# A change to a kernel

A Trainium2 kernel in raw Bass. Each change is traced through the code before it is run; then its result is given, and at the end why.

## The inputs

From the reference program:

~~~python
D_MODEL = 1024
BATCH = 1
SEQ = 512
DEPTH = 1
DEC_BATCH = 8
DEC_SEQ = 4
PAST_LEN = 4096
PAGE_SIZE = 128
HG_HEADS = 8
HG_DK = 128
HG_DV = 128
HG_WIDTH = HG_HEADS * HG_DK
HG_CHUNK = 64
SC_WIDTH = 1024
CONV_W = 3
N_GROUPS = 4
EXPERTS_PER_GROUP = 8
N_EXPERTS = N_GROUPS * EXPERTS_PER_GROUP
TOP_K = 2
D_EXPERT = 256
PLE_DIM = 256
EPS = 1e-6
IN_SIZES = (HG_WIDTH, HG_WIDTH, HG_WIDTH, HG_WIDTH, SC_WIDTH, SC_WIDTH, SC_WIDTH, D_MODEL, D_MODEL)
IN_COLS = 4 * HG_WIDTH + 3 * SC_WIDTH + 2 * D_MODEL
kernel_name = 'hgrn2_shortconv_hiermoe_ple_decode_step'
_drawn_inputs = setup_inputs
def setup_inputs(seed: int = 0) -> dict:
    key = jax.random.key(seed)
    ks = jax.random.split(key, 32)
    nrm = lambda k, shape, s=1.0: jax.random.normal(k, shape, jnp.float32) * s
    gain = lambda k, shape: 1.0 + 0.01 * jax.random.normal(k, shape, jnp.float32)
    return {
        'x_prompt': nrm(ks[0], (BATCH, SEQ, D_MODEL)),
        'x_sample': nrm(ks[1], (DEC_BATCH, DEC_SEQ, D_MODEL)),
        'state_hgrn': nrm(ks[2], (DEPTH, DEC_BATCH, HG_HEADS, HG_DK, HG_DV), 0.5),
        'state_conv': nrm(ks[3], (DEPTH, DEC_BATCH, CONV_W - 1, SC_WIDTH)),
        'p_prompt': nrm(ks[4], (DEPTH, BATCH, SEQ, PLE_DIM)),
        'p_sample': nrm(ks[5], (DEPTH, DEC_BATCH, DEC_SEQ, PLE_DIM)),
        'g_mix': gain(ks[6], (DEPTH, D_MODEL)),
        'w_in': nrm(ks[7], (DEPTH, D_MODEL, IN_COLS), D_MODEL ** -0.5),
        'hg_lower': nrm(ks[8], (DEPTH, HG_WIDTH)),
        'g_hg_out': gain(ks[9], (DEPTH, HG_WIDTH)),
        'w_br_a': nrm(ks[10], (DEPTH, HG_WIDTH, D_MODEL), HG_WIDTH ** -0.5),
        'w_conv': nrm(ks[11], (DEPTH, CONV_W, SC_WIDTH), CONV_W ** -0.5),
        'w_br_b': nrm(ks[12], (DEPTH, SC_WIDTH, D_MODEL), SC_WIDTH ** -0.5),
        'w_out': nrm(ks[13], (DEPTH, D_MODEL, D_MODEL), D_MODEL ** -0.5),
        'g_ffn': gain(ks[14], (DEPTH, D_MODEL)),
        'w_router_group': nrm(ks[15], (DEPTH, D_MODEL, N_GROUPS), D_MODEL ** -0.5),
        'b_router_group': nrm(ks[16], (DEPTH, N_GROUPS), 0.01),
        'w_router_expert': nrm(ks[17], (DEPTH, D_MODEL, N_EXPERTS), D_MODEL ** -0.5),
        'b_router_expert': nrm(ks[18], (DEPTH, N_EXPERTS), 0.01),
        'w_gate': nrm(ks[19], (DEPTH, N_EXPERTS, D_MODEL, D_EXPERT), D_MODEL ** -0.5),
        'w_up': nrm(ks[20], (DEPTH, N_EXPERTS, D_MODEL, D_EXPERT), D_MODEL ** -0.5),
        'w_down': nrm(ks[21], (DEPTH, N_EXPERTS, D_EXPERT, D_MODEL), D_EXPERT ** -0.5),
        'g_ple': gain(ks[22], (DEPTH, D_MODEL)),
        'w_ple_gate': nrm(ks[23], (DEPTH, D_MODEL, D_MODEL), D_MODEL ** -0.5),
        'w_ple_proj': nrm(ks[24], (DEPTH, PLE_DIM, D_MODEL), PLE_DIM ** -0.5),
        'g_final': gain(ks[25], (D_MODEL,)),
    }
def setup_inputs(seed=0):
    import zlib
    import numpy as np
    out = dict(_drawn_inputs(seed))
    spreads = {}
    factors = {'g_hg_out': 21.247,
     'b_router_expert': 9.715,
     'g_ple': 64.0,
     'g_final': 31.052,
     'g_ffn': 5.115,
     'b_router_group': 8.0}
    for name, (base, spread) in spreads.items():
        noise = np.random.default_rng([zlib.crc32(name.encode()), seed]).standard_normal(out[name].shape)
        drawn = base * np.exp(spread * noise) if base else spread * noise
        out[name] = __import__('jax').numpy.asarray(drawn.astype(out[name].dtype))
    for name, factor in factors.items():
        out[name] = (out[name] * factor).astype(out[name].dtype)
    return out
~~~

## The kernel

This version passes the check below. Parts that the changes do not touch are left out, as marked.

~~~python
from contextlib import ExitStack
import numpy as np
import concourse.bass as bass
from concourse import mybir
F32 = mybir.dt.float32
I32 = mybir.dt.int32
U32 = mybir.dt.uint32
U8 = mybir.dt.uint8
ALU = mybir.AluOpType
ACT = mybir.ActivationFunctionType
AX = mybir.AxisListType
P = 128
D = 1024
KT = D // P
TP = 512
NB, TB = 8, 4
TS = NB * TB
T = TP + TS
HF = T // 2
TOK = [128, 128, 128, 128, TS]
NT = len(TOK)
NH, DK = 8, 128
GH = 4
NC = TP // P
LEV = 7
NE, NG, EG = 32, 4, 8
DE = 256
PLE = 256
EPS = 1e-6
CAP = 128
RANKS = 640
FAR = 1 << 20
UW = 2 + TP + NB * (TB + 2)
COL = dict(q=0, fg=1024, v=2048, og=3072, cb=4096, cc=5120, ch=6144, ga=7168, gb=8192)
MIX = [("hT", KT * T), ("X", GH * T), ("cum", GH * T), ("Q", GH * T), ("V", NT * 512), ("Kl", GH * T),
# ... lines 36 to 70 left out
TILE_KINDS = {"xT", "fg", "q", "v", "cc", "ch", "cb", "stat", "og", "gb", "yb", "ga", "ya"}
class Count:
    def __init__(self, by=1):
        self.n, self.by = 0, by
# ... lines 75 to 77 left out
def layer(nc, a, o):
# ... lines 79 to 125 left out
    with ExitStack() as ctx:
        def sb(name, shape, dt=F32):
            return ctx.enter_context(nc.sbuf_tensor(name, shape, dt))
        def sem(name):
            return ctx.enter_context(nc.semaphore(name))
        W = sb("weights", [P, 2, KT, 512])
        arena = sb("arena", [P, sum(s for _, s in MIX)])
        R, at = {}, 0
# ... lines 134 to 137 left out
        def area(off, size):
            return arena[:, off:off + size]
        hT = R["hT"].rearrange("p (k t) -> p k t", k=KT)
        X, cum, Q, A, qc, Kl = (R[k].rearrange("p (h t) -> p h t", h=GH) for k in ("X", "cum", "Q", "A", "qc", "Kl"))
        Ql = R["Ql"].rearrange("p (h t) -> p h t", h=GH)
        V = R["V"].rearrange("p (n d) -> p n d", n=NT)
        ktT = R["ktT"][:, 0:2048].rearrange("p (h c d) -> p h c d", h=GH, c=NC)
        ktTs = R["ktT"][:, 2048:2560].rearrange("p (h d) -> p h d", h=GH)
        U = R["U"].rearrange("p (j t) -> p j t", j=GH)
        SG = R["U"][:, 0:GH * T].rearrange("p (j t) -> p j t", j=GH)
        C, oT, m = (R[k].rearrange("p (k t) -> p k t", k=KT) for k in ("C", "oT", "m"))
        S = R["S"].rearrange("p (c d) -> p c d", c=NC)
        S0 = R["S0"].rearrange("p (s b d) -> p s b d", s=2, b=NB)
        Vb = R["Vb"].rearrange("p (b d) -> p b d", b=NB)
        tmp = R["tmp"].rearrange("p (s t) -> p s t", s=2)
        xt = area(R["C@"], NT * D).rearrange("p (n d) -> p n d", n=NT)
        cs = area(R["m@"], D)
        tab0 = area(R["m@"] + D, 640).bitcast(I32)
        ident = sb("ident", [P, P])
        ones = sb("ones", [P, P])
        lmask = sb("level_masks", [P, LEV, 256], U8)
        smask = sb("sample_masks", [TS, 2, 16], U8)
        small = sb("small_consts", [P, 64])
        bmask, iota, tokno = small[:, 0:8], small[:, 8:40], small[:, 40:45]
        keep = sb("scan_keep", [P, TS])
        rows = area(R["m@"] + D + 640, P)[0:48, :]
        gain = sb("gain_cols", [P, 48])
        cst = sb("conv_hist", [P, KT, 16])
        ul = sb("conv_tail", [P, KT, 18])
        ss = sb("sum_sq", [P, NT])
        rs = sb("rstd", [P, NT])
        El = sb("exp_last", [P, GH, NC + NB])
        eps = sb("eps", [P, 2])
        tails = area(R["tmp@"], D)
        ew = [area(i * 6144, 6144) for i in range(2)]
        wgu = [e[:, 0:4096].rearrange("p (k n) -> p k n", k=KT) for e in ew]
        wdn = [e[:, 4096:6144].rearrange("p (k n) -> p k n", k=2) for e in ew]
        at = R["V@"] + NT * 512
# ... lines 176 to 180 left out
        xg = [area(at + i * D, D) for i in range(2)]
        xgT = [area(at + (2 + i) * D, D).rearrange("p (k t) -> p k t", k=KT) for i in range(2)]
# ... lines 183 to 185 left out
        sg = [area(at + i * 256, 256) for i in range(2)]
        hid = [area(at + (2 + i) * 256, 256) for i in range(2)]
        hidT = [area(at + (4 + i) * 256, 256).rearrange("p (k t) -> p k t", k=2) for i in range(2)]
        at += 6 * 256
        yo = [area(at + i * D, D) for i in range(2)]
# ... lines 191 to 193 left out
        at = R["m@"]
        pt = area(at, NT * PLE).rearrange("p (n d) -> p n d", n=NT)
        pT = area(at + NT * PLE, 2 * T).rearrange("p (k t) -> p k t", k=2)
        at = R["S@"]
# ... lines 198 to 202 left out
        M = area(at, NT * NE).rearrange("p (t e) -> p t e", t=NT)
# ... lines 204 to 207 left out
        at = R["hT@"] + 2 * 6144
        lg = area(at, 36)
        rb = area(at + 36, 36)
        g8, sel, rf = area(at + 72, 8), area(at + 80, 8), area(at + 88, 16)
        top = area(at + 104, 16).rearrange("p (k n) -> p k n", k=2)
        topi = area(at + 120, 16).bitcast(U32).rearrange("p (k n) -> p k n", k=2)
        oh = area(at + 136, 2 * NE).rearrange("p (k e) -> p k e", k=2)
        junk = area(at + 200, NE)
        slot = area(at + 232, 2 * NT).bitcast(I32).rearrange("p (t k) -> p t k", k=2)
        rec = area(at + 242, 8 * NT).bitcast(I32).rearrange("p (t k c) -> p t k c", t=NT, k=2)
        gidx = [area(at + 282 + i, 1).bitcast(I32) for i in range(2)]
        sidx = [area(at + 284 + i, 1).bitcast(I32) for i in range(2)]
        tri = area(at + 286, P)
        assert at + 286 + P <= R["V@"] + NT * 512
        ps = ctx.enter_context(nc.psum_tensor("ps", [P, 8, 512], F32))
        h2_dram = nc.dram_tensor("h2_rows", [T, D], F32).ap()
        y_dram = nc.dram_tensor("expert_rows", [2 * T, D], F32).ap()
        tab_dram = nc.dram_tensor("route_table", [NE * RANKS, 4], I32).ap()
        tile_ready = [sem(f"tile_ready{p}") for p in range(2)]
        tile_freed = [sem(f"tile_freed{p}") for p in range(2)]
        bank_ready = {b: sem(f"bank_ready{b}") for b in used}
        bank_freed = {b: sem(f"bank_freed{b}") for b in used}
        w_loaded = [sem(f"w_loaded{s}") for s in range(2)]
        x_loaded = [sem(f"x_loaded{t}") for t in range(NT)]
        id_loaded, c_loaded, rows_loaded = sem("ident_loaded"), sem("consts_loaded"), sem("rows_loaded")
        rows_ready, rows_freed = sem("rows_ready"), sem("rows_freed")
        pool_set = sem("pool_set")
        act_step, dve_step, pool_step = sem("act_step"), sem("dve_step"), sem("pool_step")
# ... lines 236 to 281 left out
        with nc.Block() as block:
            @block.sync
            def _(sp):
                sp.dma_start(ident[:, :], a["c_ident"]).then_inc(id_loaded, 16)
                for t in range(NT):
                    src = a["x_prompt"][0, t * P:t * P + P, :] if t < 4 else a["x_sample"].rearrange("b t d -> (b t) d")
                    sp.dma_start(xt[0:TOK[t], t, :], src).then_inc(x_loaded[t], 16)
                for i, (name, r0) in enumerate((("g_mix", 0), ("g_hg_out", 8), ("g_ple", 16))):
                    sp.dma_start(rows[r0:r0 + 8, :], a[name].rearrange("o (r p) -> (o r) p", p=P)).then_inc(rows_loaded, 16)
                sp.dma_start(rows[24:48, :], a["w_conv"].rearrange("o j (r p) -> (o j r) p", p=P)).then_inc(rows_loaded, 16)
                sp.dma_start(cs[0:16, :], a["state_conv"].rearrange("o b j c -> (o b j) c")).then_inc(rows_loaded, 16)
                n_chunk = [0]
                def load_chunk():
                    c = n_chunk[0]
                    n_chunk[0] += 1
                    if c >= 2:
                        last = last_tile[c - 2]
                        sp.wait_ge(tile_ready[last % 2], last // 2 + 1)
                    sp.dma_start(W[:, c % 2], chunks[c][2].rearrange("(k p) n -> p k n", p=P)).then_inc(w_loaded[c % 2], 16)
                load_chunk()
                sp.dma_start(small[:, :], a["c_small"]).then_inc(c_loaded, 16)
                sp.dma_start(lmask[:, :, :], a["c_lmask"]).then_inc(c_loaded, 16)
                sp.dma_start(smask[:, :, :], a["c_smask"]).then_inc(c_loaded, 16)
                load_chunk()
                sp.wait_ge(tab_ready, 1)
                sp.dma_start(tab_dram.rearrange("(p r) c -> p (r c)", p=P), tab0).then_inc(tab_set, 16)
                first_use = {c: min(i for i, e in enumerate(ev) if chunk_of.get(e) == c) for c in range(wo_chunk)}
                for i, (kind, x) in enumerate(ev):
                    if n_chunk[0] < len(chunks) and first_use.get(n_chunk[0] - 1, len(ev)) == i:
                        load_chunk()
                    if kind == "stA":
                        h, s = x, x % 2
                        if h >= 2:
                            sp.wait_ge(s0_out[s], 16 * (h // 2))
                        sp.dma_start(S0[:, s], a["state_hgrn"][0, :, h].rearrange("b k v -> k b v")).then_inc(s0_loaded[s], 16)
                    if kind == "stB":
                        h, s = x, x % 2
                        sp.wait_ge(dve_state, 2 * h + 1)
                        sp.dma_start(o["hgrn_prompt"][0, 0, h], S[:, NC - 1, :]).then_inc(s_out, 16)
                        sp.wait_ge(dve_state, 2 * h + 2)
                        sp.dma_start(o["hgrn_sample"][0, :, h].rearrange("b k v -> k b v"), S0[:, s]).then_inc(s0_out[s], 16)
                    if kind == "cvout":
                        sp.wait_ge(tails_ready, 1)
                        sp.dma_start(o["conv_prompt"][0, 0], tails[0:2, :]).then_inc(tails_out, 16)
                        sp.dma_start(o["conv_sample"][0].rearrange("b j c -> (b j) c"), tails[2:18, :]).then_inc(tails_out, 16)
                while n_chunk[0] < len(chunks):
                    load_chunk()
                for t in range(NT):
                    src = a["x_prompt"][0, t * P:t * P + P, :] if t < 4 else a["x_sample"].rearrange("b t d -> (b t) d")
                    sp.dma_start(x1[0:TOK[t], t, :], src).then_inc(x1_loaded, 16)
                with nc.allow_non_contiguous_dma(reason="router weights"):
                    sp.dma_start(wr[:, :, 0:4], a["w_router_group"][0].rearrange("(k p) n -> p k n", p=P)).then_inc(r_loaded, 16)
                    sp.dma_start(wr[:, :, 4:36], a["w_router_expert"][0].rearrange("(k p) n -> p k n", p=P)).then_inc(r_loaded, 16)
                sp.dma_start(rb[:, 0:4], a["b_router_group"].to_broadcast([P, 4])).then_inc(r_loaded, 16)
                sp.dma_start(rb[:, 4:36], a["b_router_expert"].to_broadcast([P, 32])).then_inc(r_loaded, 16)
                sp.dma_start(tri, a["c_tri"]).then_inc(r_loaded, 16)
                sp.dma_start(gffn, a["g_ffn"].to_broadcast([P, D])).then_inc(r_loaded, 16)
                sp.dma_start(gfin, a["g_final"].unsqueeze(0).to_broadcast([P, D])).then_inc(r_loaded, 16)
                sp.wait_ge(s_out, 16 * NH)
                sp.wait_ge(s0_out[0], 16 * 4)
                sp.wait_ge(s0_out[1], 16 * 4)
                sp.wait_ge(tails_out, 32)
            @block.gpsimd
            def _(pool):
                nc.gpsimd.memset(A, 0.0).then_inc(pool_set, 1)
                nc.gpsimd.memset(tab0, FAR).then_inc(pool_step, 1)
                pool.wait_ge(pool_step, 1)
                nc.gpsimd.memset(tab0.rearrange("p (r c) -> p r c", c=4)[:, :, 2:4], 0).then_inc(tab_ready, 1)
                for kind, x in ev:
                    if kind == "lev":
                        g, l = x
                        if l:
                            full(pool, ("sc", (g, l - 1), 3))
                        else:
                            for h in range(GH):
                                full(pool, ("kT", g, h))
                            full(pool, ("kTs", g))
                        v = lvl(Kl, l)
                        v = v[:, :, 1, :] if len(v.shape) == 4 else v[:, :, :, 1, :]
                        nc.gpsimd.memset(v, 0.0).then_inc(kl_zeroed, 1)
            @block.scalar
            def _(act):
                step, d2a_n = Count(), Count()
                def link(ins):
                    ins.then_inc(act_step, 1)
                    act.wait_ge(act_step, step.next())
# ... lines 368 to 463 left out
                def link(ins):
                    ins.then_inc(dve_step, 1)
                    dve.wait_ge(dve_step, step.next())
# ... lines 467 to 820 left out
        exp_asked, exp_done, m_ready, rank_ready = sem("exp_asked"), sem("exp_done"), sem("chosen_ready"), sem("rank_ready")
        rec_ready, rec_out, tab_in = sem("rec_ready"), sem("rec_out"), sem("table_loaded")
# ... lines 823 to 826 left out
        def load_expert(sp, e, s):
            gate = a["w_gate"][0][bass.ds(e, 1)].rearrange("e (k p) n -> p (e k) n", p=P)
            up = a["w_up"][0][bass.ds(e, 1)].rearrange("e (k p) n -> p (e k) n", p=P)
            sp.dma_start(wgu[s][:, :, 0:DE], gate).then_inc(gu_loaded[s], 16)
            sp.dma_start(wgu[s][:, :, DE:2 * DE], up).then_inc(gu_loaded[s], 16)
        def load_down(sp, e, s):
            down = a["w_down"][0][bass.ds(e, 1)].rearrange("e (k p) n -> p (e k) n", p=P)
            sp.dma_start(wdn[s][:, :, :], down).then_inc(dn_loaded[s], 16)
        with nc.Block() as block:
            @block.sync
            def _(sp):
                for s in range(2):
                    load_expert(sp, s, s)
                    load_down(sp, s, s)
                for t in range(NT):
                    sp.wait_ge(h2_ready, t + 1)
                    sp.dma_start(h2_dram[tok(t), :], h2[t % 2][0:TOK[t], :]).then_inc(h2_out[t % 2], 16)
                sp.wait_ge(rec_out, 16 * 2 * NT)
                sp.dma_start(tb, tab_dram.rearrange("(e r) c -> r e c", r=RANKS)[0:CAP]).then_inc(tab_in, 16)
                sp.wait_ge(h2_out[0], 48)
                sp.wait_ge(h2_out[1], 32)
                sp.wait_ge(tab_in, 16)
                sp.wait_ge(tab_set, 16)
            @block.gpsimd
            def _(pool):
                for i in range(2):
                    nc.gpsimd.memset(xg[i], 0.0).then_inc(xg_zero, 1)
                pool.wait_ge(xg_zero, 2)
                pool.wait_ge(tab_set, 16)
                for t in range(NT):
                    pool.wait_ge(rec_ready, t + 1)
                    for k in range(2):
                        n = TOK[t]
                        nc.gpsimd.indirect_dma_start(
                            out=tab_dram, out_offset=bass.IndirectOffsetOnAxis(ap=slot[0:n, t, k:k + 1], axis=0),
                            in_=rec[0:n, t, k, :], in_offset=None).then_inc(rec_out, 16)
                pool.wait_ge(rec_out, 16 * 2 * NT)
            @block.tensor
            def _(pe):
                mm, tr = nc.tensor.matmul, nc.tensor.transpose
                pe.wait_ge(r_loaded, 7 * 16)
                c0, c1 = wo_chunk, wo_chunk + 1
                for c in (c0, c1):
                    pe.wait_ge(w_loaded[c % 2], 16 * (c // 2 + 1))
                def project(t):
                    n, b = TOK[t], 2 * (t % 2)
                    if t >= 2:
                        pe.wait_ge(x1_ready, t - 1)
                    for k in range(KT):
                        for s, c in enumerate((c0, c1)):
                            ins = mm(ps[0:n, b + s, :], m[:, k, tok(t)], W[:, c % 2, k, :], start=(k == 0), stop=(k == KT - 1))
                    ins.then_inc(wo_ready, 1)
                project(0)
                for t in range(NT):
                    n = TOK[t]
                    if t + 1 < NT:
                        project(t + 1)
                    pe.wait_ge(h2_ready, t + 1)
                    if t:
                        pe.wait_ge(h2t_copied, t)
                    for k in range(KT):
                        ins = tr(ps[:, 4 + k // 4, (k % 4) * P:(k % 4) * P + n], h2[t % 2][0:n, k * P:k * P + P], ident[0:n, 0:n])
                    ins.then_inc(h2t_ready, 1)
                    pe.wait_ge(h2t_copied, t + 1)
                    if t:
                        pe.wait_ge(exp_asked, t)
                    for k in range(KT):
                        ins = mm(ps[0:n, 6, 0:36], h2T[:, k, 0:n], wr[:, k, :], start=(k == 0), stop=(k == KT - 1))
                    ins.then_inc(lg_ready, 1)
                    pe.wait_ge(m_ready, t + 1)
                    for u in range(t):
                        mm(ps[0:n, 7, 0:NE], ones[:, 0:n], M[:, u, :], start=(u == 0), stop=False)
                    mm(ps[0:n, 7, 0:NE], tri[0:n, 0:n], M[0:n, t, :], start=(t == 0), stop=True).then_inc(rank_ready, 1)
            @block.scalar
            def _(act):
                step = Count()
                def link(ins):
                    ins.then_inc(step2["act"], 1)
                    act.wait_ge(step2["act"], step.next())
                def norm(t):
                    n = TOK[t]
                    act.wait_ge(x1_ready, t + 1)
                    if t >= 2:
                        act.wait_ge(h2_out[t % 2], 16 * (t // 2))
                        act.wait_ge(h2t_ready, t - 1)
                    link(nc.scalar.activation(h2[t % 2][0:n, :], x1[0:n, t, :], ACT.Square, accum_out=ss[0:n, t:t + 1]))
                    link(nc.scalar.activation(ss[0:n, t:t + 1], ss[0:n, t:t + 1], ACT.Ln, bias=eps[0:n, 0:1], scale=1.0 / D))
                    nc.scalar.activation(rs[0:n, t:t + 1], ss[0:n, t:t + 1], ACT.Exp, scale=-0.5).then_inc(r_ready, 1)
                norm(0)
                for t in range(NT):
                    n = TOK[t]
                    if t + 1 < NT:
                        norm(t + 1)
                    act.wait_ge(h2t_ready, t + 1)
                    if t:
                        act.wait_ge(lg_ready, t)
                    nc.scalar.activation(h2T[:, :, 0:n], ps[:, 4:6, :].rearrange("p s (k t) -> p (s k) t", k=4)[:, :, 0:n],
                                         ACT.Copy).then_inc(h2t_copied, 1)
                    act.wait_ge(exp_asked, t + 1)
                    link(nc.scalar.activation(g8[0:n, 4:8], lg[0:n, 0:4], ACT.Exp, bias=rf[0:n, 2:3], accum_out=rf[0:n, 0:1]))
                    nc.scalar.activation(rf[0:n, 1:2], top[0:n, 1, 1:2], ACT.Exp, bias=rf[0:n, 3:4]).then_inc(exp_done, 1)
            @block.vector
            def _(dve):
                v = nc.vector
                step = Count()
                def link(ins):
                    ins.then_inc(step2["dve"], 1)
                    dve.wait_ge(step2["dve"], step.next())
                dve.wait_ge(x1_loaded, NT * 16)
                dve.wait_ge(r_loaded, 7 * 16)
                link(v.memset(rec, 0))
                def residual(t):
                    n, b = TOK[t], 2 * (t % 2)
                    dve.wait_ge(wo_ready, t + 1)
                    y = x1[0:n, t, :].rearrange("p (s d) -> p s d", s=2)
                    v.tensor_tensor(y, y, ps[0:n, b:b + 2, :], ALU.add).then_inc(x1_ready, 1)
                residual(0)
                for t in range(NT):
                    n = TOK[t]
                    if t + 1 < NT:
                        residual(t + 1)
                    dve.wait_ge(r_ready, t + 1)
                    v.scalar_tensor_tensor(h2[t % 2][0:n, :], x1[0:n, t, :], rs[0:n, t:t + 1], gffn[0:n, :], ALU.mult,
                                           ALU.mult).then_inc(h2_ready, 1)
                    dve.wait_ge(lg_ready, t + 1)
                    L = lg[0:n, :]
                    link(v.tensor_tensor(L, ps[0:n, 6, 0:36], rb[0:n, :], ALU.add))
                    link(v.memset(g8[0:n, 4:8], -3.0e38))
                    link(v.tensor_copy(g8[0:n, 0:4], L[:, 0:4]))
                    link(v.max(top[0:n, 0, :], g8[0:n, :]))
                    link(v.max_index(topi[0:n, 0, :], top[0:n, 0, :], g8[0:n, :]))
                    link(v.tensor_scalar(rf[0:n, 2:3], top[0:n, 0, 0:1], -1.0, None, ALU.mult))
                    link(v.tensor_copy(rf[0:n, 4:5], topi[0:n, 0, 0:1]))
                    link(v.tensor_scalar(junk[0:n, 0:4], iota[0:n, 0:4], rf[0:n, 4:5], None, ALU.is_equal))
                    link(v.tensor_scalar(sel[0:n, :], L[:, 4:12], junk[0:n, 0:1], None, ALU.mult))
                    for g in range(1, NG):
                        link(v.scalar_tensor_tensor(sel[0:n, :], L[:, 4 + 8 * g:12 + 8 * g], junk[0:n, g:g + 1], sel[0:n, :],
                                                    ALU.mult, ALU.add))
                    link(v.max(top[0:n, 1, :], sel[0:n, :]))
                    link(v.max_index(topi[0:n, 1, :], top[0:n, 1, :], sel[0:n, :]))
                    v.tensor_scalar(rf[0:n, 3:4], top[0:n, 1, 0:1], -1.0, None, ALU.mult).then_inc(exp_asked, 1)
                    link(v.tensor_copy(rf[0:n, 5:7], topi[0:n, 1, 0:2]))
                    for k in range(2):
                        link(v.scalar_tensor_tensor(rf[0:n, 7 + k:8 + k], rf[0:n, 4:5], float(EG), rf[0:n, 5 + k:6 + k],
                                                    ALU.mult, ALU.add))
                        link(v.tensor_scalar(oh[0:n, k, :], iota[0:n, :], rf[0:n, 7 + k:8 + k], None, ALU.is_equal))
                    v.tensor_tensor(M[0:n, t, :], oh[0:n, 0, :], oh[0:n, 1, :], ALU.add).then_inc(m_ready, 1)
                    dve.wait_ge(exp_done, t + 1)
                    link(v.tensor_scalar(rf[0:n, 9:10], rf[0:n, 1:2], 1.0, rf[0:n, 0:1], ALU.add, ALU.mult))
                    link(v.reciprocal(rf[0:n, 11:12], rf[0:n, 9:10]))
                    link(v.tensor_tensor(rf[0:n, 12:13], rf[0:n, 11:12], rf[0:n, 1:2], ALU.mult))
                    dve.wait_ge(rank_ready, t + 1)
                    for k in range(2):
                        link(v.tensor_tensor(junk[0:n, :], oh[0:n, k, :], ps[0:n, 7, 0:NE], ALU.mult))
                        link(v.tensor_reduce(rf[0:n, 13 + k:14 + k], junk[0:n, :], AX.X, ALU.add))
                        link(v.scalar_tensor_tensor(slot[0:n, t, k:k + 1], rf[0:n, 7 + k:8 + k], float(RANKS),
                                                    rf[0:n, 13 + k:14 + k], ALU.mult, ALU.add))
                        link(v.tensor_copy(rec[0:n, t, k, 0:1], tokno[0:n, t:t + 1]))
                        link(v.tensor_scalar(rec[0:n, t, k, 1:2], tokno[0:n, t:t + 1], float(k * T), None, ALU.add))
                        link(v.tensor_copy(rec[0:n, t, k, 2:3].bitcast(F32), rf[0:n, 11 + k:12 + k]))
                    v.engine_nop().then_inc(rec_ready, 1)
        gathered = [sem(f"gathered{i}") for i in range(2)]
        g_idx, s_idx = sem("gather_index"), sem("scatter_index")
        t_ready, t_cp_a, t_cp_v = sem("xg_transposed"), sem("xgT_copied_act"), sem("xgT_copied_dve")
        gu_ready, tanh_done, hid_ready = sem("gate_up_ready"), sem("tanh_done"), sem("hid_ready")
        ht_ready, ht_copied, dn_ready = sem("hidT_ready"), sem("hidT_copied"), sem("down_ready")
        yo_a, yo_v = sem("rows_copied_act"), sem("rows_copied_dve")
        y_out = [sem(f"expert_rows_out{i}") for i in range(2)]
        vstep = sem("expert_dve_step")
        ple_w, p_loaded = sem("ple_gate_loaded"), sem("ple_loaded")
        with nc.Block() as block:
            @block.sync
            def _(sp):
                for c in range(2):
                    sp.dma_start(W[:, c], a["w_ple_gate"][0][:, 512 * c:512 * c + 512].rearrange("(k p) n -> p k n", p=P)).then_inc(ple_w, 16)
                sp.dma_start(wpp, a["w_ple_proj"][0].rearrange("(k p) n -> p k n", p=P)).then_inc(p_loaded, 16)
                sp.dma_start(pt[:, 0:4, :], a["p_prompt"][0, 0].rearrange("(n p) d -> p n d", p=P)).then_inc(p_loaded, 16)
                sp.dma_start(pt[0:TS, 4, :], a["p_sample"][0].rearrange("b t d -> (b t) d")).then_inc(p_loaded, 16)
                with sp.Fori(0, NE // 2 - 1) as i:
                    for s in range(2):
                        sp.wait_ge(gu_ready, 2 * i + s + 1)
                        load_expert(sp, 2 * i + s + 2, s)
                        sp.wait_ge(dn_ready, 2 * i + s + 1)
                        load_down(sp, 2 * i + s + 2, s)
                sp.wait_ge(ple_w, 32)
                sp.wait_ge(p_loaded, 48)
            @block.gpsimd
            def _(pool):
                def gather(e, s, first=False):
                    if not first:
                        pool.wait_ge(t_ready, e - 1)
                    nc.gpsimd.tensor_copy(gidx[s], tb[:, bass.ds(e, 1), 0]).then_inc(g_idx, 1)
                    pool.wait_ge(g_idx, e + 1)
                    nc.gpsimd.indirect_dma_start(out=xg[s], out_offset=None, in_=h2_dram,
                                                 in_offset=bass.IndirectOffsetOnAxis(ap=gidx[s], axis=0),
                                                 bounds_check=T - 1, oob_is_err=False).then_inc(gathered[s], 16)
                def scatter(e, s):
                    pool.wait_ge(yo_a, e + 1)
                    pool.wait_ge(yo_v, e + 1)
                    nc.gpsimd.tensor_copy(sidx[s], tb[:, bass.ds(e, 1), 1]).then_inc(s_idx, 1)
                    pool.wait_ge(s_idx, e + 1)
                    nc.gpsimd.indirect_dma_start(out=y_dram, out_offset=bass.IndirectOffsetOnAxis(ap=sidx[s], axis=0),
                                                 in_=yo[s], in_offset=None,
                                                 bounds_check=2 * T - 1, oob_is_err=False).then_inc(y_out[s], 16)
                gather(0, 0, True)
                gather(1, 1, True)
                with pool.Fori(0, NE // 2 - 1) as i:
                    for s in range(2):
                        gather(2 * i + s + 2, s)
                        scatter(2 * i + s, s)
                scatter(NE - 2, 0)
                scatter(NE - 1, 1)
                for s in range(2):
                    pool.wait_ge(y_out[s], 16 * (NE // 2))
            def phases(eng, prologue, body, tail):
                prologue()
                with eng.Fori(0, NE // 2 - 1) as i:
                    for s in range(2):
                        body(2 * i + s, s, True, True)
                body(NE - 2, 0, True, False)
                body(NE - 1, 1, False, False)
            @block.tensor
            def _(pe):
                mm, tr = nc.tensor.matmul, nc.tensor.transpose
                def turn(e, s, n):
                    pe.wait_ge(gathered[s], n)
                    if not (isinstance(e, int) and e == 0):
                        pe.wait_ge(t_cp_a, e)
                        pe.wait_ge(t_cp_v, e)
                    for k in range(KT):
                        ins = tr(ps[:, k // 4, (k % 4) * P:(k % 4) * P + P], xg[s][:, k * P:k * P + P], ident[:, :])
                    ins.then_inc(t_ready, 1)
                def gate_up(e, s, n, first=False):
                    pe.wait_ge(gu_loaded[s], n)
                    pe.wait_ge(t_cp_a, e + 1)
                    pe.wait_ge(t_cp_v, e + 1)
                    if not first:
                        pe.wait_ge(hid_ready, e - 1)
                    for k in range(KT):
                        ins = mm(ps[:, 2 + s, :], xgT[s][:, k, :], wgu[s][:, k, :], start=(k == 0), stop=(k == KT - 1))
                    ins.then_inc(gu_ready, 1)
                def body(e, s, more, more2):
                    half = (e - s) // 2 if isinstance(e, int) else None
                    i16 = lambda add: 16 * (half + add) if half is not None else 8 * (e - s) + 16 * add
                    pe.wait_ge(hid_ready, e + 1)
                    for k in range(2):
                        ins = tr(ps[:, 6, k * P:k * P + P], hid[s][:, k * P:k * P + P], ident[:, :])
                    ins.then_inc(ht_ready, 1)
                    if more:
                        n1 = 1 if s == 0 else 2
                        gate_up(e + 1, 1 - s, 2 * i16(n1), first=False)
                    if more2:
                        turn(e + 2, s, i16(2))
                    pe.wait_ge(dn_loaded[s], i16(1))
                    pe.wait_ge(ht_copied, e + 1)
                    pe.wait_ge(yo_a, e)
                    pe.wait_ge(yo_v, e)
                    for k in range(2):
                        for c in range(2):
                            ins = mm(ps[:, 4 + c, :], hidT[s][:, k, :], wdn[s][:, k, 512 * c:512 * c + 512], start=(k == 0),
                                     stop=(k == 1))
                    ins.then_inc(dn_ready, 1)
                def prologue():
                    turn(0, 0, 16)
                    turn(1, 1, 16)
                    gate_up(0, 0, 32, first=True)
                phases(pe, prologue, body, None)
            @block.scalar
            def _(act):
                def copy_t(e, s):
                    act.wait_ge(t_ready, e + 1)
                    if not isinstance(e, int) or e >= 2:
                        act.wait_ge(gu_ready, e - 1)
                    nc.scalar.activation(xgT[s][:, 0:4, :], ps[:, 0, :].rearrange("p (k t) -> p k t", k=4),
                                         ACT.Copy).then_inc(t_cp_a, 1)
                def gate(e, s):
                    act.wait_ge(gu_ready, e + 1)
                    if not isinstance(e, int) or e >= 2:
                        act.wait_ge(hid_ready, e - 1)
                    nc.scalar.activation(sg[s], ps[:, 2 + s, 0:DE], ACT.Tanh, scale=0.5).then_inc(tanh_done, 1)
                def rows_out(e, s, n):
                    act.wait_ge(dn_ready, e + 1)
                    act.wait_ge(y_out[s], n)
                    nc.scalar.activation(yo[s][:, 0:512], ps[:, 4, :], ACT.Copy).then_inc(yo_a, 1)
                def body(e, s, more, more2):
                    if more:
                        gate(e + 1, 1 - s)
                    if more2:
                        copy_t(e + 2, s)
                    rows_out(e, s, 8 * (e - s))
                def prologue():
                    copy_t(0, 0)
                    copy_t(1, 1)
                    gate(0, 0)
                phases(act, prologue, body, None)
            @block.vector
            def _(dve):
                v = nc.vector
                def copy_t(e, s):
                    dve.wait_ge(t_ready, e + 1)
                    if not isinstance(e, int) or e >= 2:
                        dve.wait_ge(gu_ready, e - 1)
                    v.tensor_copy(xgT[s][:, 4:8, :], ps[:, 1, :].rearrange("p (k t) -> p k t", k=4)).then_inc(t_cp_v, 1)
                def gate(e, s):
                    dve.wait_ge(tanh_done, e + 1)
                    v.tensor_scalar(sg[s], sg[s], 0.5, 0.5, ALU.mult, ALU.add).then_inc(vstep, 1)
                    dve.wait_ge(vstep, 2 * e + 1)
                    v.tensor_tensor(sg[s], sg[s], ps[:, 2 + s, 0:DE], ALU.mult).then_inc(vstep, 1)
                    dve.wait_ge(vstep, 2 * e + 2)
                    if not isinstance(e, int) or e >= 2:
                        dve.wait_ge(ht_ready, e - 1)
                    v.scalar_tensor_tensor(hid[s], sg[s], tb[:, bass.ds(e, 1), 2].bitcast(F32),
                                           ps[:, 2 + s, DE:2 * DE], ALU.mult, ALU.mult).then_inc(hid_ready, 1)
                def rows_out(e, s, n):
                    dve.wait_ge(dn_ready, e + 1)
                    dve.wait_ge(y_out[s], n)
                    v.tensor_copy(yo[s][:, 512:1024], ps[:, 5, :]).then_inc(yo_v, 1)
                def body(e, s, more, more2):
                    dve.wait_ge(ht_ready, e + 1)
                    if not isinstance(e, int) or e >= 2:
                        dve.wait_ge(dn_ready, e - 1 if isinstance(e, int) else e)
                    v.tensor_copy(hidT[s], ps[:, 6, 0:DE].rearrange("p (k t) -> p k t", k=2)).then_inc(ht_copied, 1)
                    if more:
                        gate(e + 1, 1 - s)
                    if more2:
                        copy_t(e + 2, s)
                    rows_out(e, s, 8 * (e - s))
                def prologue():
                    copy_t(0, 0)
                    copy_t(1, 1)
                    gate(0, 0)
                phases(dve, prologue, body, None)
        y_in = [sem(f"expert_rows_in{i}") for i in range(2)]
        x2_ready, r3_ready, h3_ready, h3t_ready, h3t_copied = (sem(n) for n in (
            "x2_ready", "rstd3_ready", "h3_ready", "h3t_ready", "h3t_copied"))
        pg_ready, pp_ready, tanh3, x3_ready, r4_ready, out_ready = (sem(n) for n in (
            "ple_gate_ready", "ple_proj_ready", "tanh3_done", "x3_ready", "rstd4_ready", "out_ready"))
        pt_ready, pt_copied, y_stored = sem("pT_ready"), sem("pT_copied"), sem("y_stored")
        step3 = {k: sem(f"{k}_step3") for k in ("act", "dve")}
        with nc.Block() as block:
            @block.sync
            def _(sp):
                def load_rows(t):
                    n = TOK[t]
                    if t >= 2:
                        sp.wait_ge(x2_ready, t - 1)
                    for k in range(2):
                        r0 = k * T + t * P
                        sp.dma_start(yk[t % 2][k][0:n, :], y_dram[r0:r0 + n, :]).then_inc(y_in[t % 2], 16)
                load_rows(0)
                load_rows(1)
                for t in range(NT):
                    n = TOK[t]
                    if t + 2 < NT:
                        load_rows(t + 2)
                    sp.wait_ge(out_ready, t + 1)
                    dst = o["y_prompt"][0, t * P:t * P + P, :] if t < 4 else o["y_sample"].rearrange("b t d -> (b t) d")
                    sp.dma_start(dst, out3[0:n, :]).then_inc(y_stored, 16)
                sp.wait_ge(y_stored, 16 * NT)
            @block.tensor
            def _(pe):
                mm, tr = nc.tensor.matmul, nc.tensor.transpose
                for t in range(NT):
                    n = TOK[t]
                    for k in range(2):
                        if t == 0 or True:
                            ins = tr(ps[:, 6 + k, 0:n] if t < 4 else ps[:, 6 + k, 0:n], pt[0:n, t, k * P:k * P + P], ident[0:n, 0:n])
                    ins.then_inc(pt_ready, 1)
                    pe.wait_ge(pt_copied, t + 1)
                for t in range(NT):
                    n = TOK[t]
                    pe.wait_ge(h3_ready, t + 1)
                    if t:
                        pe.wait_ge(h3t_copied, t)
                    for k in range(KT):
                        ins = tr(ps[:, k // 4, (k % 4) * P:(k % 4) * P + n], h3[0:n, k * P:k * P + P], ident[0:n, 0:n])
                    ins.then_inc(h3t_ready, 1)
                    pe.wait_ge(h3t_copied, t + 1)
                    if t:
                        pe.wait_ge(tanh3, t)
                    for k in range(KT):
                        for c in range(2):
                            ins = mm(ps[0:n, 2 + c, :], h3T[:, k, 0:n], W[:, c, k, :], start=(k == 0), stop=(k == KT - 1))
                    ins.then_inc(pg_ready, 1)
                    if t:
                        pe.wait_ge(x3_ready, t)
                    for k in range(2):
                        for c in range(2):
                            ins = mm(ps[0:n, 4 + c, :], pT[:, k, tok(t)], wpp[:, k, 512 * c:512 * c + 512], start=(k == 0),
                                     stop=(k == 1))
                    ins.then_inc(pp_ready, 1)
            @block.scalar
            def _(act):
                step = Count()
                def link(ins):
                    ins.then_inc(step3["act"], 1)
                    act.wait_ge(step3["act"], step.next())
                def rms(t, junk_row, done):
                    n = TOK[t]
                    link(nc.scalar.activation(junk_row[0:n, :], x1[0:n, t, :], ACT.Square, accum_out=ss[0:n, t:t + 1]))
                    link(nc.scalar.activation(ss[0:n, t:t + 1], ss[0:n, t:t + 1], ACT.Ln, bias=eps[0:n, 0:1], scale=1.0 / D))
                    nc.scalar.activation(rs[0:n, t:t + 1], ss[0:n, t:t + 1], ACT.Exp, scale=-0.5).then_inc(done, 1)
                for t in range(NT):
                    n = TOK[t]
                    act.wait_ge(x2_ready, t + 1)
                    rms(t, s3, r3_ready)
                    act.wait_ge(pg_ready, t + 1)
                    link(nc.scalar.activation(s3[0:n, :].rearrange("p (s d) -> p s d", s=2), ps[0:n, 2:4, :], ACT.Tanh,
                                              scale=0.5))
                    act.nop().then_inc(tanh3, 1)
                    act.wait_ge(x3_ready, t + 1)
                    if t:
                        act.wait_ge(y_stored, 16 * t)
                    rms(t, out3, r4_ready)
            @block.vector
            def _(dve):
                v = nc.vector
                step = Count()
                def link(ins):
                    ins.then_inc(step3["dve"], 1)
                    dve.wait_ge(step3["dve"], step.next())
                for t in range(NT):
                    n = TOK[t]
                    dve.wait_ge(pt_ready, t + 1)
                    v.tensor_copy(pT[:, :, tok(t)], ps[:, 6:8, 0:n]).then_inc(pt_copied, 1)
                for t in range(NT):
                    n, x = TOK[t], x1[0:TOK[t], t, :]
                    dve.wait_ge(y_in[t % 2], 32 * (t // 2 + 1))
                    link(v.tensor_tensor(x, x, yk[t % 2][0][0:n, :], ALU.add))
                    v.tensor_tensor(x, x, yk[t % 2][1][0:n, :], ALU.add).then_inc(x2_ready, 1)
                    dve.wait_ge(r3_ready, t + 1)
                    if t:
                        dve.wait_ge(h3t_ready, t)
                    v.tensor_scalar(h3[0:n, :], x, rs[0:n, t:t + 1], None, ALU.mult).then_inc(h3_ready, 1)
                    dve.wait_ge(h3t_ready, t + 1)
                    if t:
                        dve.wait_ge(pg_ready, t)
                    v.tensor_tensor(h3T[:, :, 0:n], ps[:, 0:2, :].rearrange("p s (k t) -> p (s k) t", k=4)[:, :, 0:n],
                                    gain[:, 16:24].unsqueeze(2).to_broadcast([P, 8, n]), ALU.mult).then_inc(h3t_copied, 1)
                    dve.wait_ge(tanh3, t + 1)
                    dve.wait_ge(pp_ready, t + 1)
                    s = s3[0:n, :]
                    link(v.scalar_tensor_tensor(s.rearrange("p (s d) -> p s d", s=2), s.rearrange("p (s d) -> p s d", s=2), 1.0,
                                                ps[0:n, 4:6, :], ALU.add, ALU.mult))
                    v.scalar_tensor_tensor(x, s, 0.5, x, ALU.mult, ALU.add).then_inc(x3_ready, 1)
                    dve.wait_ge(r4_ready, t + 1)
                    v.scalar_tensor_tensor(out3[0:n, :], x, rs[0:n, t:t + 1], gfin[0:n, :], ALU.mult, ALU.mult).then_inc(out_ready, 1)
                    dve.wait_ge(out_ready, t + 1)
_INS = ['x_prompt', 'x_sample', 'state_hgrn', 'state_conv', 'p_prompt', 'p_sample', 'g_mix', 'w_in', 'hg_lower',
# ... lines 1276 to 1278 left out
_OUTS = [("y_prompt", (1, TP, D)), ("y_sample", (NB, TB, D)), ("hgrn_prompt", (1, 1, NH, DK, DK)),
         ("conv_prompt", (1, 1, 2, D)), ("hgrn_sample", (1, NB, NH, DK, DK)), ("conv_sample", (1, NB, 2, D))]
def constants():
# ... lines 1282 to 1284 left out
    for l in range(LEV):
# ... lines 1286 to 1288 left out
        lmask[:, l] = np.tile(late, (1, NC))
# ... lines 1290 to 1297 left out
def kernel(**inputs):
# ... lines 1299 to 1301 left out
    arrays, ins, outs = {}, {}, {}
# ... lines 1303 to 1306 left out
    for name, x in arrays.items():
        ins[name[3:]] = nc.dram_tensor(name, x.shape, mybir.dt.from_np(x.dtype), kind="ExternalInput").ap()
    for name, shape in _OUTS:
        outs[name] = nc.dram_tensor(f"out_{name}", shape, F32, kind="ExternalOutput").ap()
# ... lines 1311 to 1314 left out
~~~

## The check

Each version is built for the chip and then run in the instruction-level simulator with its race detector on. The run must end, and the outputs must be finite and agree with the reference within bounds. A version can fail by a data race, a semaphore race, a deadlock, NaN or inf, wrong values, a read of memory that it has not written, or a refusal by the build. The simulator fills memory that was never written with NaN and refuses most reads of bytes that still belong to an earlier tile.

## Change 1, to the kernel above

~~~diff
--- before.py
+++ after.py
@@ -218,7 +218,9 @@
         gidx = [area(at + 282 + i, 1).bitcast(I32) for i in range(2)]
         sidx = [area(at + 284 + i, 1).bitcast(I32) for i in range(2)]
         tri = area(at + 286, P)
-        assert at + 286 + P <= R["V@"] + NT * 512
+        ftab = area(at + 414, 4).bitcast(I32)
+        flag = area(at + 418, 1)[0:1].bitcast(I32)
+        assert at + 419 <= R["V@"] + NT * 512
         ps = ctx.enter_context(nc.psum_tensor("ps", [P, 8, 512], F32))
         h2_dram = nc.dram_tensor("h2_rows", [T, D], F32).ap()
         y_dram = nc.dram_tensor("expert_rows", [2 * T, D], F32).ap()
@@ -897,6 +899,9 @@
                     for u in range(t):
                         mm(ps[0:n, 7, 0:NE], ones[:, 0:n], M[:, u, :], start=(u == 0), stop=False)
                     mm(ps[0:n, 7, 0:NE], tri[0:n, 0:n], M[0:n, t, :], start=(t == 0), stop=True).then_inc(rank_ready, 1)
+                for u in range(NT):
+                    ins = mm(ps[:, 7, NE:2 * NE], ones[0:TOK[u], :], M[0:TOK[u], u, :], start=(u == 0), stop=(u == NT - 1))
+                ins.then_inc(rank_ready, 1)
             @block.scalar
             def _(act):
                 step = Count()
@@ -985,6 +990,9 @@
                         link(v.tensor_scalar(rec[0:n, t, k, 1:2], tokno[0:n, t:t + 1], float(k * T), None, ALU.add))
                         link(v.tensor_copy(rec[0:n, t, k, 2:3].bitcast(F32), rf[0:n, 11 + k:12 + k]))
                     v.engine_nop().then_inc(rec_ready, 1)
+                dve.wait_ge(rank_ready, NT + 1)
+                link(v.tensor_reduce(rf[:, 15:16], ps[:, 7, NE:2 * NE], AX.X, ALU.max))
+                link(v.tensor_scalar(flag, rf[0:1, 15:16], float(CAP), None, ALU.is_gt))
         gathered = [sem(f"gathered{i}") for i in range(2)]
         g_idx, s_idx = sem("gather_index"), sem("scatter_index")
         t_ready, t_cp_a, t_cp_v = sem("xg_transposed"), sem("xgT_copied_act"), sem("xgT_copied_dve")
@@ -1017,6 +1025,7 @@
                         pool.wait_ge(t_ready, e - 1)
                     nc.gpsimd.tensor_copy(gidx[s], tb[:, bass.ds(e, 1), 0]).then_inc(g_idx, 1)
                     pool.wait_ge(g_idx, e + 1)
+                    pool.wait_ge(tab_in, 16)
                     nc.gpsimd.indirect_dma_start(out=xg[s], out_offset=None, in_=h2_dram,
                                                  in_offset=bass.IndirectOffsetOnAxis(ap=gidx[s], axis=0),
                                                  bounds_check=T - 1, oob_is_err=False).then_inc(gathered[s], 16)
@@ -1025,6 +1034,7 @@
                     pool.wait_ge(yo_v, e + 1)
                     nc.gpsimd.tensor_copy(sidx[s], tb[:, bass.ds(e, 1), 1]).then_inc(s_idx, 1)
                     pool.wait_ge(s_idx, e + 1)
+                    pool.wait_ge(tab_in, 16)
                     nc.gpsimd.indirect_dma_start(out=y_dram, out_offset=bass.IndirectOffsetOnAxis(ap=sidx[s], axis=0),
                                                  in_=yo[s], in_offset=None,
                                                  bounds_check=2 * T - 1, oob_is_err=False).then_inc(y_out[s], 16)
@@ -1156,6 +1166,85 @@
                     copy_t(1, 1)
                     gate(0, 0)
                 phases(dve, prologue, body, None)
+        over = nc.values_load(flag, min_val=0, max_val=1)
+        f_w, f_tab, f_xg, f_y = (sem(n) for n in ("more_weights", "more_table", "more_gathered", "more_stored"))
+        f_t, f_tc, f_gu, f_tanh, f_hid, f_ht, f_hc, f_dn, f_yo, f_done, f_v = (sem("more_" + n) for n in (
+            "transposed", "copied", "gate_up", "tanh", "hid", "hidT", "hidT_copied", "down", "rows", "done", "dve_step"))
+        BLOCKS = (T - CAP + P - 1) // P
+        with nc.If(over > 0):
+            with nc.Block() as block:
+                @block.sync
+                def _(sp):
+                    with sp.Fori(0, NE) as e:
+                        sp.wait_ge(f_done, BLOCKS * e)
+                        sp.dma_start(wgu[0][:, :, 0:DE], a["w_gate"][0][bass.ds(e, 1)].rearrange("e (k p) n -> p (e k) n", p=P)).then_inc(f_w, 16)
+                        sp.dma_start(wgu[0][:, :, DE:2 * DE], a["w_up"][0][bass.ds(e, 1)].rearrange("e (k p) n -> p (e k) n", p=P)).then_inc(f_w, 16)
+                        sp.dma_start(wdn[0], a["w_down"][0][bass.ds(e, 1)].rearrange("e (k p) n -> p (e k) n", p=P)).then_inc(f_w, 16)
+                        sp.wait_ge(f_w, 48 * e + 48)
+                        with sp.Fori(0, BLOCKS) as b:
+                            sp.wait_ge(f_done, BLOCKS * e + b)
+                            sp.dma_start(ftab, tab_dram[bass.ds(RANKS * e + P * b + CAP, P), :]).then_inc(f_tab, 16)
+                    sp.wait_ge(f_done, BLOCKS * NE)
+                @block.gpsimd
+                def _(pool):
+                    with pool.Fori(0, NE * BLOCKS) as j:
+                        pool.wait_ge(f_tab, 16 * j + 16)
+                        pool.wait_ge(tab_in, 16)
+                        nc.gpsimd.indirect_dma_start(out=xg[0], out_offset=None, in_=h2_dram,
+                                                     in_offset=bass.IndirectOffsetOnAxis(ap=ftab[:, 0:1], axis=0),
+                                                     bounds_check=T - 1, oob_is_err=False).then_inc(f_xg, 16)
+                        pool.wait_ge(f_yo, j + 1)
+                        pool.wait_ge(tab_in, 16)
+                        nc.gpsimd.indirect_dma_start(out=y_dram, out_offset=bass.IndirectOffsetOnAxis(ap=ftab[:, 1:2], axis=0),
+                                                     in_=yo[0], in_offset=None, bounds_check=2 * T - 1,
+                                                     oob_is_err=False).then_inc(f_y, 16)
+                        pool.wait_ge(f_y, 16 * j + 16)
+                        nc.gpsimd.tensor_copy(gidx[0], ftab[:, 0:1]).then_inc(f_done, 1)
+                        pool.wait_ge(f_done, j + 1)
+                @block.tensor
+                def _(pe):
+                    mm, tr = nc.tensor.matmul, nc.tensor.transpose
+                    with pe.Fori(0, NE * BLOCKS) as j:
+                        pe.wait_ge(f_xg, 16 * j + 16)
+                        for k in range(KT):
+                            ins = tr(ps[:, k // 4, (k % 4) * P:(k % 4) * P + P], xg[0][:, k * P:k * P + P], ident[:, :])
+                        ins.then_inc(f_t, 1)
+                        pe.wait_ge(f_tc, j + 1)
+                        for k in range(KT):
+                            ins = mm(ps[:, 2, :], xgT[0][:, k, :], wgu[0][:, k, :], start=(k == 0), stop=(k == KT - 1))
+                        ins.then_inc(f_gu, 1)
+                        pe.wait_ge(f_hid, j + 1)
+                        for k in range(2):
+                            ins = tr(ps[:, 6, k * P:k * P + P], hid[0][:, k * P:k * P + P], ident[:, :])
+                        ins.then_inc(f_ht, 1)
+                        pe.wait_ge(f_hc, j + 1)
+                        for k in range(2):
+                            for c in range(2):
+                                ins = mm(ps[:, 4 + c, :], hidT[0][:, k, :], wdn[0][:, k, 512 * c:512 * c + 512],
+                                         start=(k == 0), stop=(k == 1))
+                        ins.then_inc(f_dn, 1)
+                @block.scalar
+                def _(act):
+                    with act.Fori(0, NE * BLOCKS) as j:
+                        act.wait_ge(f_gu, j + 1)
+                        nc.scalar.activation(sg[0], ps[:, 2, 0:DE], ACT.Tanh, scale=0.5).then_inc(f_tanh, 1)
+                @block.vector
+                def _(dve):
+                    v = nc.vector
+                    with dve.Fori(0, NE * BLOCKS) as j:
+                        dve.wait_ge(f_t, j + 1)
+                        v.tensor_copy(xgT[0], ps[:, 0:2, :].rearrange("p s (k t) -> p (s k) t", k=4)).then_inc(f_tc, 1)
+                        dve.wait_ge(f_tanh, j + 1)
+                        v.tensor_scalar(sg[0], sg[0], 0.5, 0.5, ALU.mult, ALU.add).then_inc(f_v, 1)
+                        dve.wait_ge(f_v, 2 * j + 1)
+                        v.tensor_tensor(sg[0], sg[0], ps[:, 2, 0:DE], ALU.mult).then_inc(f_v, 1)
+                        dve.wait_ge(f_v, 2 * j + 2)
+                        v.scalar_tensor_tensor(hid[0], sg[0], ftab[:, 2:3].bitcast(F32), ps[:, 2, DE:2 * DE], ALU.mult,
+                                               ALU.mult).then_inc(f_hid, 1)
+                        dve.wait_ge(f_ht, j + 1)
+                        v.tensor_copy(hidT[0], ps[:, 6, 0:DE].rearrange("p (k t) -> p k t", k=2)).then_inc(f_hc, 1)
+                        dve.wait_ge(f_dn, j + 1)
+                        v.tensor_copy(yo[0].rearrange("p (s d) -> p s d", s=2), ps[:, 4:6, :]).then_inc(f_yo, 1)
         y_in = [sem(f"expert_rows_in{i}") for i in range(2)]
         x2_ready, r3_ready, h3_ready, h3t_ready, h3t_copied = (sem(n) for n in (
             "x2_ready", "rstd3_ready", "h3_ready", "h3t_ready", "h3t_copied"))
~~~

### Trace

1. The hunks in order.
   - Hunk 1: adds `ftab` (4 words at +414) and `flag` (1 word at +418, partition 0), and changes the assert to `at + 419`.
   - Hunk 2 (PE): adds five matmuls into bank 7, columns 32:64, all 128 partitions, with one more `rank_ready` increment.
   - Hunk 3 (DVE): adds a wait for `rank_ready` >= 6, a max into `rf[:, 15:16]`, and a compare into `flag`.
   - Hunks 4 and 5 (Pool): add `wait_ge(tab_in, 16)` in `gather` and in `scatter`.
   - Hunk 6: adds `values_load`, 15 semaphores and a conditional block with a second expert pass over `ftab`, `xg[0]`, `xgT[0]`, `wgu[0]`, `wdn[0]`, `sg[0]`, `hid[0]`, `hidT[0]`, `yo[0]` and banks 0, 1, 2, 4, 5, 6.

2. Space. `tri` covers +286 to +413, `ftab` +414 to +417, `flag` +418. The assert covers up to +419, and the three do not overlap. The old bound was +414, so growth is 5 words per partition inside an existing arena. `rf` is `area(at + 88, 16)`, so its column 15 is its last word (+103), and `top` begins at +104. Before the change `rf` was used up to column 14 (`13 + k` with k = 1). Column 15 is free.

3. Do the new matmuls read only written bytes? `M[0:TOK[u], u, :]` has 128 rows for u = 0..3 and 32 rows for u = 4. `pe.wait_ge(m_ready, t + 1)` at t = 4 requires 5, so all five slices are written. `ones[0:TOK[u], :]` gives an output of 128 partitions by 32 columns. Operands are in SBUF and output is fp32 in PSUM, which is legal. All 128 rows of `ps[:, 7, 32:64]` are written, so the reduce over `rf[:, 15:16]` reads no unwritten word.

4. Accumulation bits. The first new matmul has `start=True`. The PSUM page of the Trainium skill says such a matmul clears bits, not data, over the 2 KiB bank in the quadrants it writes. The rank group in columns 0:32 has already received its `stop=True` matmul, and nothing accumulates there afterwards. The rank sums keep their data, so the values are not harmed by the clearing.

5. Semaphore counts. `rank_ready` reaches 1..5 through the loop and 6 through the added group. For t = 4 DVE waits for 5, then at the end for 6 (`NT + 1`). PE matmuls complete in program order, so the sixth increment follows the fifth. Could the sixth satisfy an earlier wait wrongly? The wait for 5 is a threshold and all the increments come from the same engine in order. It closes.

6. Is bank 7 free when the new matmuls start? On PE the sequence at t = 4 is: wait `m_ready` >= 5, four `ones` matmuls, then `tri[0:n, 0:n], M[0:n, t, :]` with `.then_inc(rank_ready, 1)`. The loop ends and the next PE instruction is `mm(ps[:, 7, NE:2 * NE], ...)`. No wait stands between them.

7. On DVE at t = 4, n = 32: `dve.wait_ge(rank_ready, t + 1)` passes at 5, then `junk[0:n, :], oh[0:n, k, :], ps[0:n, 7, 0:NE]` reads bank 7, partitions 0..31, columns 0..31. It does this for k = 0 and, five linked instructions later, for k = 1. Both reads become eligible at `rank_ready` = 5, exactly when PE is free to write bank 7 on partitions 0..127. Same bank, same quadrant 0, two engines.

8. Does anything order them indirectly? DVE's only later wait on PE is `dve.wait_ge(rank_ready, NT + 1)`, placed after both reads. It orders the new reduce after the matmuls, not the matmuls after the rank reads. PE waits for nothing from DVE after `m_ready` = 5, and DVE signals that before the rank reads. The block boundary comes too late.

9. Do disjoint columns save it? The byte ranges differ (0:128 bytes against 128:256 of the bank). The PSUM page says that a TensorE write and a VectorE read of one bank and quadrant at once raise a collision even at disjoint columns, and that guarding must be by bank. So the pair is a conflict though no byte is shared.

10. Was this pair ordered for earlier t? For t = 0 the rank reads finish before DVE produces `m_ready` = 2, because each is linked through `step2["dve"]`. PE waits for that before touching bank 7 at t = 1. The same holds for t = 1..3. Only the trailing group lacks such a wait.

11. Flag and load. `link` waits for the reduce before the compare, and again for the compare. `flag` is one I32 word on partition 0, written from `rf[0:1, 15:16]`. The expert pass writes `gidx` and `sidx` at +282 to +285 and none of the printed areas at +418. `values_load` follows that block.

12. The `tab_in` waits. The second block already has `sp.wait_ge(tab_in, 16)` before it ends, so 16 is present. No added Pool wait can hang.

13. Is the conditional block entered? There are 544 tokens with two choices each, 1088 rows over 32 experts, 34 on average. The router biases are scaled only to around 0.08 and 0.1. A load above 128 is unlikely, so `over` is probably 0.

14. If entered, its bounds are `BLOCKS = (544 - 128 + 127) // 128 = 4`. The last slice of an expert is 128 + 384 to 640, equal to `RANKS`. Trip 0: `f_tab` 16, `f_xg` 16, `f_t`, `f_tc`, `f_gu`, `f_tanh`, `f_v` 2, `f_hid`, `f_ht`, `f_hc`, `f_dn`, `f_yo`, `f_y` 16, `f_done` 1. The next `ftab` load waits for `f_done` >= 1. A middle trip, j = 64 (e = 16, b = 0), waits for `f_done` >= 64 and `f_w` >= 816. The last, j = 127, ends at 128. DVE reads bank 2 only after `f_tanh`, so ACT and DVE do not meet there. No cycle appears.

15. Weighing. Sizes, counts and operand rules hold, and the second pass is serial and probably skipped. The one fault met is in the always executed part: PE's load count into bank 7 has no order against DVE's rank reads for t = 4. No printed line closes it. Values could still be right if only bytes were compared, which leaves some chance of a pass. The forecast is a data race of the PSUM bank kind.

Verdict before the run: it fails with a data race (chance of passing: 27 in 100).

### Result

The version failed with a data race.

~~~text
PsumBankConflict: PSUM bank conflict (core 0): DVE READ(ps) and the earlier PE WRITE(ps) both use PSUM bank 7, partitions 0-31, and nothing orders them: the earlier instruction is PE instruction #2109 and engine DVE is only synchronized with PE instructions through #2104.
Prior Instruction I-4474 :  PE Matmult out=[dt.float32@ps_set+3616:[[4096, 128], [1, 32]]] in=[dt.float32@arena_set+43432:[[43592, 32], [1, 32]], dt.float32@ones_set:[[128, 32], [1, 128]]] start_tensor_calc=False stop_tensor_calc=True tile_size=(32, 128) tile_position=(0, 0)  update:S[rank_ready]++1
Current Instruction I-4918 : DVE TensorTensor wait:S[rank_ready]>=5 out=[dt.float32@arena_set+12488:[[43592, 32], [1, 32]]] in=[dt.float32@arena_set+12424:[[43592, 32], [1, 32]], dt.float32@ps_set+3584:[[4096, 32], [1, 32]]] op=AluOpType.mult  update:S[dve_step2]++1
~~~

## Trying a fix

Steps 6 to 9 found it: I-4918 is the t = 4 rank read, admitted at `rank_ready` >= 5, and I-4474, PE #2109, is the last of the five added matmuls on bank 7. PE needs a wait for both reads; `rec_ready` = `NT` follows them.

~~~diff
--- before.py
+++ after.py
@@ -900,4 +900,5 @@
                         mm(ps[0:n, 7, 0:NE], ones[:, 0:n], M[:, u, :], start=(u == 0), stop=False)
                     mm(ps[0:n, 7, 0:NE], tri[0:n, 0:n], M[0:n, t, :], start=(t == 0), stop=True).then_inc(rank_ready, 1)
+                pe.wait_ge(rec_ready, NT)
                 for u in range(NT):
                     ins = mm(ps[:, 7, NE:2 * NE], ones[0:TOK[u], :], M[0:TOK[u], u, :], start=(u == 0), stop=(u == NT - 1))
~~~

DVE raises `rec_ready` to 5 only after its linked rank reads at t = 4, so all five added matmuls follow both. That increment needs only `rank_ready` >= 5, not 6, so no cycle forms, and no increment past 5 exists. What remains is a fault hidden behind this one, in the `flag` load or the conditional block, whose surroundings are partly left out. The final reduce is already ordered by `rank_ready` >= 6, so a pass is likely. Chance of passing: 87 in 100.

The patched version passed the check.

The pass confirms that PE's wait for `rec_ready` to reach `NT` orders all five added matmuls after DVE's last rank reads. It does not prove the conditional pass, and the patched version was not run on a chip. The patch cures the fault and keeps the whole change. It gives up the overlap of those matmuls with DVE's rank work at t = 4, including the five linked instructions after the k = 1 read.

## Why change 1 failed

The deciding rule is in the Trainium skill's PSUM page: guard PSUM by bank and quadrant, even at disjoint columns. Before the change, the `m_ready` wait of the next t protected these reads, and after t = 4 no PE write to bank 7 followed in that block.

On a chip, if the accesses overlap in time, that page gives a collision error (status 1004) and wrong read data, so harm is possible. It was not run there.

The trace in hindsight. Steps 6 to 9 decided it, and step 10 rightly says why earlier t are ordered.

Step 3 misnames an operand: the added reduce reads `ps[:, 7, NE:2 * NE]` and writes `rf[:, 15:16]`; it does not read `rf`. Step 15's "PE's load count into bank 7" means the five added matmuls, which count the rows of each expert, so that step names the right writes.

Step 11's claim that nothing overwrites `flag` rests partly on left-out area addresses. Step 13's expert load is an estimate. Step 14's conditional pass was not shown to be run.

To carry over. When matmuls are added after the last trip of a loop and reuse a PSUM bank, check that they are ordered after the other engine's last access, read or write, to that bank and quadrant. A direct wait or a chain of waits can give that order; disjoint columns cannot.
